# A change to a kernel

A Trainium2 kernel in raw Bass. Each change is traced through the code before it is run; then its result is given, and at the end why.

## The inputs

From the reference program:

~~~python
D_MODEL = 1024
BATCH = 1
SEQ = 512
DEPTH = 1
HEAD_DIM = 64
FOX_HEADS = 8
SB_HEADS = 4
POOL_GROUPS = 4
POOL_WINDOWS = (2, 4, 8, 16)
POOL_GROUP_DIM = 64
FOX_W = FOX_HEADS * HEAD_DIM
SB_W = SB_HEADS * HEAD_DIM
POOL_W = POOL_GROUPS * POOL_GROUP_DIM
D_MIX = FOX_W + POOL_W + SB_W
Q_BLOCK = 128
EPS = 1e-6
NEG = -1e30
IN_SPLITS = (
    FOX_W, FOX_W, FOX_W, FOX_W,
    FOX_HEADS,
    POOL_W, POOL_W,
    SB_W, SB_W, SB_W, SB_W,
)
D_IN = sum(IN_SPLITS)
DEPTH_2 = 2
N_A_LAYERS = DEPTH_2 // 2
N_B_LAYERS = DEPTH_2 - N_A_LAYERS
M_HEADS = 4
M_DV = D_MODEL // M_HEADS
M_DK = M_DV // 2
M_CHUNK = 64
GATE_CAP = 15.0
M_QK_W = M_HEADS * M_DK
M_V_W = M_HEADS * M_DV
M_IN_COLS = 2 * M_QK_W + 2 * M_V_W + 2 * M_HEADS
M_SPLITS = [M_QK_W, 2 * M_QK_W, 2 * M_QK_W + M_V_W, 2 * M_QK_W + 2 * M_V_W, 2 * M_QK_W + 2 * M_V_W + M_HEADS]
A_HEAD_DIM = 64
A_Q_HEADS = D_MODEL // A_HEAD_DIM
A_KV_HEADS = 4
A_GROUP = A_Q_HEADS // A_KV_HEADS
WINDOW = 128
PLE_DIM = 256
def setup_inputs(seed=0):
    out = dict(first_inputs(seed))
    for name, value in second_inputs(seed + 1).items():
        if name != "x":
            out[name + "_2"] = value
    return out
def setup_inputs(seed=0):
    import zlib
    import numpy as np
    out = dict(_drawn_inputs(seed))
    spreads = {}
    factors = {'norm_g': 4.388,
     'q_norm_g': 31.036,
     'k_norm_g': 26.308,
     'pool_scale': 22.882,
     'a_b_igate_2': 200.0,
     'a_head_norm_g_2': 200.0,
     'kv_b_2': 8.0,
     'b_b_q_2': 47.857,
     'b_sinks_2': 8.0,
     'b_b_o_2': 4.247,
     'ple_b_gate_2': 8.0,
     'a_b_fgate_2': 8.0}
    for name, (base, spread) in spreads.items():
        noise = np.random.default_rng([zlib.crc32(name.encode()), seed]).standard_normal(out[name].shape)
        drawn = base * np.exp(spread * noise) if base else spread * noise
        out[name] = __import__('jax').numpy.asarray(drawn.astype(out[name].dtype))
    for name, factor in factors.items():
        out[name] = (out[name] * factor).astype(out[name].dtype)
    return out
~~~

## The kernel

This version passes the check below. Parts that the changes do not touch are left out, as marked.

~~~python
from contextlib import ExitStack
import numpy as np
import concourse.bass as bass
from concourse import mybir
F32 = mybir.dt.float32
F32R = mybir.dt.float32r
I32 = mybir.dt.int32
BF16 = mybir.dt.bfloat16
ACT = mybir.ActivationFunctionType
ALU = mybir.AluOpType
P = 128
T = 512
NT = T // P
D = 1024
KD = D // P
D_FF = 4 * D
HALF_FF = D_FF // 2 // P
HD = 64
FOX_HEADS, SB_HEADS, POOL_GROUPS = 8, 4, 4
M_HEADS, M_DK, M_DV = 4, 128, 256
Q_HEADS, KV_HEADS = 16, 4
# ... lines 22 to 30 left out
ACC = 4
# ... lines 32 to 42 left out
        self.first, self.tiles, self.per_tile, self.reader = first, tiles, per_tile, reader
# ... lines 44 to 46 left out
        self.before = act_before if reader == "act" else dve_before
def plan():
    out, block, act, dve = {}, 0, 0, 0
    for name, tiles, per_tile, reader in PHASES:
# ... lines 51 to 56 left out
def constant_columns():
# ... lines 58 to 86 left out
    at, cols = {}, []
    for name, a in parts.items():
        a = np.asarray(a, np.float32)
        at[name] = (sum(x.shape[1] for x in cols), a.shape[1])
        cols.append(a)
    return at, np.ascontiguousarray(np.concatenate(cols, 1))
CONST_AT, CONSTANTS = constant_columns()
# ... lines 94 to 97 left out
PARAM_AT = {}
for _name, _width in PARAM_WIDTHS:
    PARAM_AT[_name] = (sum(w for _, w in PARAM_AT.values()), _width)
N_PARAMS = sum(w for _, w in PARAM_WIDTHS)
Q_ORDER = [(2 * g + half) * 4 + j for g in range(2) for j in range(4) for half in range(2)]
# ... lines 103 to 116 left out
def early(i, n):
    return isinstance(i, int) and i < n
def build(nc, x, weights, constants, params, positions, ple_in, out, stop=None, probe=None):
    with ExitStack() as ctx:
# ... lines 121 to 125 left out
        A_hi = sb("A_hi", [P, KD, T], F32R)
# ... lines 127 to 131 left out
        PARAM = sb("PARAM", [P, N_PARAMS])
        SUM, SQSUM = sb("SUM", [P, T]), sb("SQSUM", [P, T])
        SQ = sb("SQ", [P, 2, T])
        MEAN, RSTD = sb("MEAN", [P, T]), sb("RSTD", [P, T])
        COS, SIN = sb("COS", [P, T]), sb("SIN", [P, T])
        MIX = sb("MIX", [P, 2, T])
        SMALL = sb("SMALL", [P, 64])
        GK = sb("GK", [P, 2])
        EPS_COL = sb("EPS_COL", [P, 2])
        HOLD, HOLD_ACT = sb("HOLD", [1, 1 + W_SLOTS]), sb("HOLD_ACT", [1, 9])
        IDENT_B, FOX_MASK_B = sb("IDENT_B", [P, P], BF16), sb("FOX_MASK_B", [P, P], BF16)
# ... lines 143 to 148 left out
        with ExitStack() as part:
            QK = sb("QK", [P, 8, T], F32, part)
# ... lines 151 to 154 left out
            with ExitStack() as sub:
# ... lines 156 to 159 left out
                STAGE_Q, STAGE_K = sb("STAGE_Q", [P, T], F32, sub), sb("STAGE_K", [P, T], F32, sub)
                PR, PT = sb("PR", [P, 2, T], F32, sub), sb("PT", [P, 2, T], F32, sub)
                O_T = sb("O_T", [P, NT, P], F32, sub)
# ... lines 163 to 165 left out
            with ExitStack() as sub:
                SP_T = sb("SP_T", [P, NT, T], F32, sub)
                SB_TMP = sb("SB_TMP", [P, 2, T], F32, sub)
                ATT = sb("ATT", [P, NT, T], F32, sub)
        with ExitStack() as part:
# ... lines 171 to 180 left out
            with ExitStack() as sub:
                MK = sb("MK", [P, T], F32, sub)
                DEC = sb("DEC", [P, NT, T], F32, sub)
                DIAG = sb("DIAG", [P, NT, P], F32, sub)
        with ExitStack() as part:
            QK3 = sb("QK3", [P, 10, T], F32, part)
            V3 = sb("V3", [P, NT, 2, P], F32, part)
            RAWQ, ROT = sb("RAWQ", [P, 2, T], F32, part), sb("ROT", [P, T], F32, part)
            STAGE_Q3 = sb("STAGE_Q3", [P, T], F32, part)
            PR3, PT3 = sb("PR3", [P, 2, T], F32, part), sb("PT3", [P, 2, T], F32, part)
            O_T3 = sb("O_T3", [P, NT, P], F32, part)
# ... lines 192 to 198 left out
        PS = ctx.enter_context(nc.psum_tensor("PS", [P, 8, T], F32))
        def const(name, width=None, row=slice(None), skip=0):
            at, full = CONST_AT[name]
            return CONST[row, at + skip:at + skip + (width or full)]
        def param(name, i=0, rows=slice(None)):
            at = PARAM_AT[name][0]
# ... lines 205 to 211 left out
        a_hi, a_lo = sem("a_hi"), sem("a_lo")
# ... lines 213 to 221 left out
        mix_ready = sem("mix_ready")
# ... lines 223 to 229 left out
        sb_scored, sb_soft, sb_sp1, sb_sp, sb_summed, sb_att, sb_weighed = (
            sem("sb_" + n) for n in ("scored", "soft", "sp1", "sp", "summed", "att", "weighed"))
# ... lines 232 to 234 left out
        m_staged, m_scored, m_diag, m_dec, m_w, m_weighed, m_h, m_aggr, m_sd, m_normed, m_turned = (
            sem("m_" + n) for n in ("staged", "scored", "diag", "dec", "w", "weighed", "h", "aggr", "sd", "normed", "turned"))
        rope_swapped, roped = sem("rope_swapped"), sem("roped")
        class Attention:
            def __init__(self, name):
                self.staged = sem(name + "_staged")
                self.scored = sem(name + "_scored")
                self.scores_read = sem(name + "_scores_read")
                self.maxed = sem(name + "_maxed")
                self.exped = sem(name + "_exped")
# ... lines 245 to 247 left out
                self.o_read = sem(name + "_o_read")
                self.pair_turned = sem(name + "_pair_turned")
        FOX, SWA = Attention("fox"), Attention("swa")
        def fox_keys(i):
# ... lines 252 to 258 stand in the diff
            return bass.ds(p * 2 + (at + h), 1)
        H2F = MQK[:].rearrange("p a t -> p (a t)").rearrange("p (h i c) -> p h i c", h=M_HEADS, i=NT)
        class Own:
            def __init__(self, eng, s):
# ... lines 263 to 267 left out
            def wait(self):
                n = self.n
                if self.loop is not None:
                    n = self.start + (self.n - self.start) + self.loop * self.per
                self.eng.wait_ge(self.s, n)
            def enter(self, loop, per):
                self.loop, self.start, self.per = loop, self.n, per
            def leave(self, rounds):
                assert self.n - self.start == self.per, (self.n - self.start, self.per)
                self.n = self.start + rounds * self.per
                self.loop = None
        A_STAGE = {n: i for i, n in enumerate(["norm", "mixed1", "x1", "mixed2", "ln0", "ln1", "ple0", "mixed3",
# ... lines 280 to 282 left out
        def _(sp):
            sp.dma_start(X[:], x).then_inc(x_in, 16)
            sp.dma_start(CONST[:], constants).then_inc(c_in, 16)
            sp.dma_start(PARAM[:], params).then_inc(c_in, 16)
# ... lines 287 to 315 left out
        def _(pe):
            def product(phase, hi, lo, ready, ready_at, tiles_k=KD, beside=None):
# ... lines 318 to 322 left out
                def tile(i, j):
                    bank = j % ACC
                    if not early(i, ACC):
                        pe.wait_ge(sums_read[ph.reader], ph.before + i - ACC + 1)
                    for b in range(per):
                        slot = (ph.first + j * per + b) % W_SLOTS
                        pe.wait_ge(w_lo, i * per + (ph.first + b + 1))
                        for k in range(KD):
# ... lines 331 to 334 left out
                            first, last = kk == 0, kk == per * KD - 1
# ... lines 336 to 346 left out
            def turn_values(phase, at):
                ph = PLAN[phase]
                def turn(i):
                    pe.wait_ge(by_act, ph.before + i + 1)
                    if i >= 2:
                        pe.wait_ge(v_ready, at + i - 1)
                    for t in range(NT):
                        mm = pe.transpose(PS[:, beside_bank(i), t * P:t * P + P], SQ[:, i % 2, t * P:t * P + P],
                                          const("ident"))
                    mm.then_inc(turned, 1)
                return turn
            def angles():
                pe.wait_ge(c_in, 32)
                pe.wait_ge(pos_float, 1)
                pe.matmul(PS[:, 6, :], const("one", row=slice(0, 1)), POS_F[:], start=True, stop=True).then_inc(pos_wide, 1)
            def first_norm():
                pe.wait_ge(sq_added, KD)
                pe.matmul(PS[:, 5, :], const("mean"), SQSUM[:], start=True, stop=True).then_inc(stats_done, 1)
            def head_norm(i):
# ... lines 366 to 368 left out
                pe.matmul(PS[:, beside_bank(i), :], const("head_mean"), SQ[:, i % 2, :], start=True,
                          stop=True).then_inc(qk_ms, 1)
            def spread_rows(rows, n, ready, ready_at, spread, used, banks):
                pe.wait_ge(ready, ready_at)
                for h in range(n):
                    if h >= len(banks):
                        pe.wait_ge(used, h - len(banks) + 1)
                    pe.matmul(PS[:, banks[h % len(banks)], :], const("select", P, slice(0, rows.shape[0]), h * P), rows,
# ... lines 377 to 391 stand in the diff
                        if log_gates is not None:
                            pe.matmul(PS[:, bank, 0:width], ONE_B[:], log_gates(p, h)[:, 0:width], start=False, stop=False)
                        mw = mask.shape[1] if width >= mask.shape[1] else width
                        mm = pe.matmul(PS[:, bank, width - mw:width], IDENT_B[:], mask[:, mask.shape[1] - mw:], start=False,
                                       stop=True)
                        mm.then_inc(S.scored, 1)
                    def transposes(n):
                        first, width = keys(n % NT)
                        pe.wait_ge(S.exped, u(n) + 1)
                        if not early(u(n), 2):
                            pe.wait_ge(S.turned_read, u(n) - 1)
                        for j in range(width // P):
                            mm = pe.transpose(PS[:, 6 + n % 2, j * P:j * P + P], PR_[:, n % 2, j * P:j * P + P],
                                              const("ident"))
                        mm.then_inc(S.turned, 1)
                    def weigh(n):
                        h, i = n // NT, n % NT
                        first, width = keys(i)
                        pe.wait_ge(S.turned_read, u(n) + 1)
                        if not early(u(n), 2):
                            pe.wait_ge(S.o_read, u(n) - 1)
                        for j in range(width // P):
                            mm = pe.matmul(PS[:, n % 2, 0:HD], PT_[:, n % 2, j * P:j * P + P],
                                           values(p, first // P + j, h), start=j == 0, stop=(j + 1) * P == width)
# ... lines 416 to 432 stand in the diff
                    pe.wait_ge(pooled, c + 1)
                    at = PARAM_AT["w_pool"][0] + c * P
                    pe.matmul(PS[:, 3, :], PARAM[:, at:at + P], POOLED[:], start=True, stop=True).then_inc(pool_done, 1)
            def stick_breaking():
                for h in range(SB_HEADS):
                    c, half = h // 2, slice(h % 2 * HD, h % 2 * HD + HD)
# ... lines 439 to 444 left out
                    for j in range(NT):
                        width = T - j * P
                        pe.matmul(PS[:, j, 0:width], const("minus_later"), SP_T[:, j, 0:width], start=False,
                                  stop=True, skip_group_check=True)
                        for i in range(j + 1, NT):
                            pe.matmul(PS[:, j, (i - j) * P:width], const("minus_one"), SP_T[:, i, 0:T - i * P],
                                      start=False, stop=True, skip_group_check=True)
                        pe.matmul(PS[:, j, 0:P], const("ident"), const("before_add"), start=False, stop=True,
                                  skip_group_check=True).then_inc(sb_summed, 1)
                    for j in range(NT):
                        pe.wait_ge(sb_att, NT * h + j + 1)
                        mm = pe.matmul(PS[half, 4 + c, j * P:T], V1[:, j, 4 + c, half], ATT[:, j, 0:T - j * P],
                                       start=j == 0, stop=j == NT - 1, skip_group_check=True)
                    mm.then_inc(sb_weighed, 1)
            def matrix_memory():
                pe.wait_ge(m_rows, 1)
                for t in range(NT):
                    for r in range(2):
                        mm = pe.transpose(PS[:, 6, (t * 2 + r) * M_HEADS:(t * 2 + r + 1) * M_HEADS],
                                          ROWS[:, r * 3, t * P:t * P + P], const("ident", M_HEADS, slice(0, M_HEADS)))
                mm.then_inc(m_cols_turned, 1)
                spread_rows(ROWS[:, 2, :], M_HEADS, m_rows, 1, m_spread, m_spread_read, (4, 5))
                def head(h, round_, first=False):
# ... lines 468 to 473 left out
                    for i in range(NT):
# ... lines 475 to 477 left out
                        for j in range(i + 1):
                            mm = pe.matmul(PS[:, 4 + i, 0:M_DV + 1], DEC[:, j, (i - j) * P:(i - j + 1) * P],
# ... lines 480 to 486 left out
                for f in range(KD):
                    if f >= 2:
                        pe.wait_ge(mix_ready, 2 * KD + f - 1)
                    for t in range(NT):
                        h, c = f // 2, f % 2
                        mm = pe.transpose(PS[:, 4 + f % 2, t * P:t * P + P],
# ... lines 493 to 506 left out
            def embed(l):
# ... lines 508 to 511 left out
                for i in range(KD):
# ... lines 513 to 517 left out
                    for k in range(2):
                        w = slice((quarter * 2 + k) * P, (quarter * 2 + k + 1) * P)
# ... lines 520 to 522 left out
                        mm = pe.matmul(PS[:, i % ACC, :], W_hi[:, slot, w], P_lo[:, k, :], start=False, stop=k == 1)
                    if quarter == 3:
                        mm.then_inc(block_done, 1)
                    else:
                        mm.then_inc(proj_part, 1)
            def rope_swap(i):
# ... lines 529 to 532 left out
                pe.matmul(PS[:, beside_bank(i), :], const("rope"), RAWQ[:, i % 2, :], start=True,
# ... lines 534 to 539 left out
            from_a("v1", "norm", turn_values("v1", 0))
            from_a("silu1", "norm")
            pair = softmax_attention(FOX, fox_keys, (PR, PT, O_T, STAGE_Q, STAGE_K),
                                     lambda p, j, h: V1[:, j, p, h * HD:h * HD + HD], FOX_MASK_B,
                                     lambda p, h: NEG_C[:, p * 2 + h, :])
# ... lines 545 to 553 stand in the diff
            from_a("out1", "mixed1")
            from_a("gates2", "x1")
            from_a("qk2", "x1")
            from_a("v2", "x1", turn_values("v2", 6))
            from_a("o2", "x1")
# ... lines 559 to 564 left out
            embed(0)
            from_a("rope3", "ple0", rope_swap)
            pe.wait_ge(roped, 10)
            from_a("v3", "ple0", turn_values("v3", 14))
            pe.wait_ge(v_ready, 16)
# ... lines 570 to 578 stand in the diff
            embed(1)
        @block.scalar
        def _(act):
            own = Own(act, act_own)
            held = [0]
            def sums(phase, step):
                ph = PLAN[phase]
                def tile(i, j):
                    act.wait_ge(block_done, (i + 1) * int(ph.per_tile) + ph.first)
                    step(i, PS[:, j % ACC, :], ph.before + i)
                grouped(act, ph.tiles, tile, ACC)
            def split(source, k, stage, ready, at):
                act.wait_ge(ready, at)
                act.activation(A_hi[:, k, :], source, ACT.Copy).then_inc(a_hi, 1)
            def hold():
                at = held[0] = held[0] % 8 + 1
                act.activation(HOLD_ACT[:, at:at + 1], HOLD_ACT[:, 0:1], ACT.Copy)
            def log_one_plus_exp(dst, src):
                own(act.activation(dst, src, ACT.Abs))
                own.wait()
                own(act.activation(dst, dst, ACT.Exp, scale=-1.0))
                own.wait()
                return act.activation(dst, dst, ACT.Ln, bias=1.0)
# ... lines 602 to 620 left out
            def head_sd(i):
# ... lines 622 to 624 left out
                act.activation(MIX[:, i % 2, :], PS[:, 4 + i % 2, :], ACT.Sqrt, bias=EPS_COL[:, 0:1]).then_inc(qk_sd, 1)
            def fox_qk(i, bank, at):
                act.activation(QK[:, i, :], bank, ACT.Copy).then_inc(by_act, 1)
                act.wait_ge(by_act, at + 1)
                if i >= 2:
                    act.wait_ge(qk_ms, i - 1)
                act.activation(SQ[:, i % 2, :], QK[:, i, :], ACT.Square).then_inc(qk_sq, 1)
                if i:
                    head_sd(i - 1)
            def read_spread(dst, n, spread, used, banks):
                for h in range(n):
                    act.wait_ge(spread, h + 1)
                    act.activation(dst[:, h, :], PS[:, banks[h % len(banks)], :], ACT.Copy).then_inc(used, 1)
            def sb_pool(i, bank, at):
                if i < 2:
                    act.activation(SBQK[:, i, :], bank, ACT.Copy, scale=QK_SCALE).then_inc(by_act, 1)
                elif i < 4:
                    act.activation(SBQK[:, i, :], bank, ACT.Copy).then_inc(by_act, 1)
                else:
                    act.activation(PX[:, i - 4, PAD:], bank, ACT.Copy).then_inc(by_act, 1)
            def values(at_v, bias=False):
                def step(i, bank, at):
                    if i >= 2:
                        act.wait_ge(turned, at_v + i - 1)
                    if bias:
                        act.activation(SQ[:, i % 2, :], bank, ACT.Identity, bias=param("b_v", i)).then_inc(by_act, 1)
                    else:
                        act.activation(SQ[:, i % 2, :], bank, ACT.Copy).then_inc(by_act, 1)
                return step
            def into(dst, func, bias=None):
                def step(i, bank, at):
# ... lines 656 to 664 stand in the diff
                        _, width = keys(n % NT)
                        act.wait_ge(S.turned, u(n) + 1)
# ... lines 667 to 693 stand in the diff
                    for j in range(NT):
                        width = T - j * P
                        act.wait_ge(sb_scored, NT * h + j + 1)
                        if NT * h + j >= 2:
                            act.wait_ge(sb_sp1, NT * h + j - 1)
                        tmp = SB_TMP[:, j % 2, 0:width]
                        log_one_plus_exp(tmp, PS[:, j, 0:width]).then_inc(sb_soft, 1)
                    for j in range(NT):
                        width = T - j * P
# ... lines 703 to 705 left out
                        act.activation(ATT[:, j, 0:width], PS[:, j, 0:width], ACT.Exp).then_inc(sb_att, 1)
                    if h % 2:
                        c = h // 2
                        split(MIX[:, c, :], 6 + c, 1, mix_ready, 8 + 6 + c + 1)
            def memory_gates(i, bank, at):
                act.activation(MG[:, 0, :], bank[0:36], ACT.Identity, bias=param("b_gates", 0, slice(0, 36))).then_inc(by_act, 1)
                act.wait_ge(by_act, at + 1)
                act.activation(MG[:, 1, :], MG[:, 0, :], ACT.Tanh, scale=1.0 / CAP).then_inc(m_tanh, 1)
                act.wait_ge(m_capped, 1)
                fg = slice(32, 32 + M_HEADS)
                log_one_plus_exp(MG[fg, 0, :], MG[fg, 2, :]).then_inc(m_soft, 1)
                act.wait_ge(m_log_f, 1)
                act.activation(ROWS[:, 3, :], MG[fg, 1, :], ACT.Copy).then_inc(m_shifted, 1)
            def matrix_memory():
# ... lines 720 to 722 left out
                act.activation(MCOL[:, :, 1, :], cols[:, :, 1, :], ACT.Exp, scale=-1.0).then_inc(m_cols, 1)
                act.wait_ge(m_cols, 1)
                read_spread(NEG_M, M_HEADS, m_spread, m_spread_read, (4, 5))
                def head(h, first=False):
# ... lines 727 to 732 left out
                    for j in range(NT):
# ... lines 734 to 737 left out
                        if j + 1 < NT:
                            act.activation(DEC[:, j, P:T - j * P], NEG_M[:, h, (j + 1) * P:T], ACT.Exp,
                                           bias=u).then_inc(m_dec, 1)
# ... lines 741 to 744 left out
                act.activation(SMALL[:, 16:32].rearrange("p (h i) -> p h i", h=M_HEADS), AGGR[:, :, :, 1], ACT.Sqrt,
                               bias=EPS_COL[:, 1:2]).then_inc(m_sd, 1)
# ... lines 747 to 762 left out
            def mlp(l):
                for half, letter in enumerate("ab"):
                    base = HALF_FF * (2 * l + half)
                    def hidden(i, bank, at):
# ... lines 767 to 772 left out
                        act.activation(H_hi[:, i, :], SQR[:, slot, :], ACT.Copy).then_inc(h_hi, 1)
                    ph = PLAN[f"up{l}{letter}"]
                    at_j = [0]
                    def tile(i, j):
                        at_j[0] = j
                        act.wait_ge(block_done, i + (ph.first + 1))
# ... lines 779 to 781 left out
            def embed(l):
# ... lines 783 to 786 left out
                act.activation(P_hi[:], SQ[:], ACT.Copy).then_inc(p_hi, 1)
# ... lines 788 to 794 left out
            def rope(i, bank, at):
                if i >= 2:
                    act.wait_ge(roped, i - 1)
                act.activation(RAWQ[:, i % 2, :], bank, ACT.Identity, bias=param("b_rope", i)).then_inc(by_act, 1)
# ... lines 799 to 802 left out
            head_sd(7)
            act.wait_ge(fox_rows, 3)
            for part in range(3):
                act.dma_start(NEG_C[part:part + 1, :, :], FF_PART[:, part, :]).then_inc(fox_gates_in, 16)
# ... lines 807 to 818 stand in the diff
            act.wait_ge(block_done, PLAN["out1"].last)
            for k in range(KD):
                split(X[:, k, :], k, 2, by_dve, PLAN["out1"].before + k + 1)
            sums("gates2", memory_gates)
            sums("qk2", into(lambda i: MQK[:, 2 * i if i < M_HEADS else 2 * (i - M_HEADS) + 1, :], ACT.Copy))
# ... lines 824 to 826 left out
            squares("out2", 0)
            layer_norm(0, "mix_g0", "mix_b0", "ln0")
            mlp(0)
            embed(0)
# ... lines 831 to 842 stand in the diff
            embed(1)
            act.wait_ge(out_done, 16 * KD)
        @block.vector
        def _(dve):
            own = Own(dve, dve_own)
            def low_part(k, stage_at, source):
                dve.wait_ge(a_hi, k + (stage_at + 1))
                dve.tensor_tensor(A_lo[:, k, :], source, A_hi[:, k, :].bitcast(F32), ALU.subtract).then_inc(a_lo, 1)
# ... lines 851 to 858 left out
            def angles():
# ... lines 860 to 867 left out
                own(dve.tensor_scalar(ANG[:], PS[:, 6, :], const("inv_freq"), None, ALU.mult))
                own.wait()
                own(dve.tensor_scalar(TURN[:], ANG[:], 1.0 / two_pi, magic, ALU.mult, ALU.add))
                own.wait()
                own(dve.tensor_scalar(TURN[:], TURN[:], magic, None, ALU.subtract))
                own.wait()
# ... lines 874 to 893 left out
            def first_norm():
# ... lines 895 to 899 left out
                for k in range(KD):
                    mix_slot(k, 0)
                    dve.scalar_tensor_tensor(out=MIX[:, k % 2, :], in0=X[:, k, :], scalar=param("norm_g", k), in1=RSTD[:],
                                             op0=ALU.mult, op1=ALU.mult).then_inc(mix_ready, 1)
# ... lines 904 to 909 left out
            def fox_gates():
# ... lines 911 to 913 left out
                own.wait()
                own(running_sum(FF[:, 1, :], FF[:, 2, :]))
                own.wait()
                own(dve.tensor_scalar(FF[:, 0, :], FF[:, 1, :], -1.0, None, ALU.mult))
                own.wait()
                for part in range(3):
                    dve.tensor_copy(FF_PART[:, part, :], FF[:, 0, :]).then_inc(fox_rows, 1)
                    if part < 2:
                        dve.wait_ge(fox_rows, part + 1)
                        own(dve.tensor_tensor(FF[:, 0, :], FF[:, 0, :], FF_PART[:, part, :], ALU.subtract))
                        own.wait()
            def fox_qk():
                for i in range(8):
                    dve.wait_ge(qk_sd, i + 1)
                    own(dve.reciprocal(MIX[:, i % 2, :], MIX[:, i % 2, :]))
                    own.wait()
                    g = GK[:, 0:1] if i < 4 else param("k_norm_g")
                    dve.scalar_tensor_tensor(out=QK[:, i, :], in0=QK[:, i, :], scalar=g, in1=MIX[:, i % 2, :],
                                             op0=ALU.mult, op1=ALU.mult).then_inc(qk_normed, 1)
            def store_values(at_v, n, dst):
                for i in range(n):
# ... lines 935 to 941 stand in the diff
                        h, i = n // NT, n % NT
                        dve.wait_ge(S.weighed, u(n) + 1)
                        total = SMALL[:, 4 + n % 4:5 + n % 4]
                        if sinks:
                            own(dve.tensor_tensor(total, total, SMALL[:, 8 + n % 4:9 + n % 4], ALU.add))
                            own.wait()
                        own(dve.reciprocal(SMALL[:, 14 + n % 2:15 + n % 2], total))
                        own.wait()
                        dve.tensor_scalar(O_[:, i, h * HD:h * HD + HD], PS[:, n % 2, 0:HD], SMALL[:, 14 + n % 2:15 + n % 2],
                                          None, ALU.mult).then_inc(S.o_read, 1)
# ... lines 952 to 958 stand in the diff
                            dve.tensor_scalar(SMALL[:, n % 4:n % 4 + 1], SMALL[:, 12 + n % 2:13 + n % 2],
                                              sinks(p, n // NT), -1.0, ALU.max, ALU.mult).then_inc(S.maxed, 1)
# ... lines 961 to 970 stand in the diff
                        dve.tensor_tensor(MIX[:, 0, :], PS[:, 2, :], gate(p), ALU.mult).then_inc(mix_ready, 1)
# ... lines 972 to 977 stand in the diff
                for c in range(2):
                    src, dst = PX[:, c, :], 0
                    steps = POOL_WINDOWS[2 * c + 1].bit_length() - 1
                    for s in range(steps):
                        rows = slice(HD, P) if s == steps - 1 else slice(0, P)
                        own.wait()
# ... lines 984 to 986 left out
                    own.wait()
# ... lines 988 to 990 left out
                    own(dve.tensor_scalar(POOLED[0:HD, :], WIN[0:HD, narrow, PAD:], const("inv_window", 1, slice(0, HD), c),
                                          None, ALU.mult))
                    own(dve.tensor_scalar(POOLED[HD:P, :], WIN[HD:P, wide, PAD:], const("inv_window", 1, slice(HD, P), c),
                                          None, ALU.mult))
                    own.wait()
                    own(dve.tensor_tensor(POOLED[:, 0:PAD], POOLED[:, 0:PAD], const("count_fix", PAD, skip=c * PAD), ALU.mult))
                    own.wait()
# ... lines 998 to 1000 left out
                    dve.scalar_tensor_tensor(out=MIX[:, c, :], in0=PS[:, 3, :], scalar=param("pool_scale", c),
                                             in1=G1[:, 4 + c, :], op0=ALU.mult, op1=ALU.mult).then_inc(mix_ready, 1)
                    low_part(4 + c, 8, MIX[:, c, :])
            def stick_breaking():
                for h in range(SB_HEADS):
                    for j in range(NT):
                        width = T - j * P
                        dve.wait_ge(sb_soft, NT * h + j + 1)
                        dve.scalar_tensor_tensor(out=SP_T[:, j, 0:width], in0=PS[:, j, 0:width], scalar=0.0,
                                                 in1=SB_TMP[:, j % 2, 0:width], op0=ALU.max, op1=ALU.add).then_inc(sb_sp1, 1)
# ... lines 1011 to 1113 left out
            def matrix_memory():
# ... lines 1115 to 1160 left out
                for f in range(KD):
                    dve.wait_ge(m_turned, f + 1)
                    mix_slot(f, 24)
                    dve.scalar_tensor_tensor(out=MIX[:, f % 2, :], in0=PS[:, 4 + f % 2, :], scalar=param("head_g", f),
                                             in1=O2[:, f, :], op0=ALU.mult, op1=ALU.mult).then_inc(mix_ready, 1)
                    if f:
                        low_part(f - 1, 24, MIX[:, (f - 1) % 2, :])
                low_part(KD - 1, 24, MIX[:, (KD - 1) % 2, :])
            def rope():
                ph = PLAN["rope3"]
                for i in range(10):
                    s = 1.0 if i < 2 else QK_SCALE
                    dve.wait_ge(rope_swapped, i + 1)
                    own(dve.scalar_tensor_tensor(out=QK3[:, i, :], in0=RAWQ[:, i % 2, :], scalar=s, in1=COS[:],
# ... lines 1175 to 1179 left out
                    own.wait()
                    dve.tensor_tensor(QK3[:, i, :], QK3[:, i, :], ROT[:], ALU.add).then_inc(roped, 1)
            prepare()
            dve.wait_ge(c_in, 32)
            dve.tensor_copy(IDENT_B[:], const("ident"))
            dve.tensor_copy(FOX_MASK_B[:], const("fox_mask"))
            dve.tensor_copy(BAND_MASK_B[:], const("band_mask"))
            dve.tensor_copy(ONE_B[:], const("one", P, slice(0, 3)))
            own(dve.tensor_scalar(GK[:, 0:1], param("q_norm_g"), QK_SCALE, None, ALU.mult))
            angles()
            first_norm()
            fox_gates()
            fox_qk()
# ... lines 1193 to 1203 stand in the diff
            for k in range(KD):
                low_part(k, KD * A_STAGE["x1"], X[:, k, :])
            memory_gates()
            store_values(6, 8, lambda i: V2[:, :, i // 2, i % 2 * P:i % 2 * P + P])
            matrix_memory()
            residual("out2", 0, ALPHA)
            layer_norm(0, KD * A_STAGE["ln0"])
            mlp(0)
            layer_norm(1, KD * A_STAGE["ln1"])
            embed(0)
# ... lines 1214 to 1227 stand in the diff
            layer_norm(3, KD * A_STAGE["ln3"])
            embed(1)
def _blocks(w):
    k, m = w.shape
# ... lines 1232 to 1237 left out
def lay_out(a):
# ... lines 1239 to 1262 left out
    def col(v, at=0):
# ... lines 1264 to 1272 left out
    sinks = np.broadcast_to(a["b_sinks_2"][0][np.array(Q_ORDER)][None, :], (P, Q_HEADS))
# ... lines 1274 to 1309 left out
~~~

## The check

Each version is built for the chip and then run in the instruction-level simulator with its race detector on. The run must end, and the outputs must be finite and agree with the reference within bounds. A version can fail by a data race, a semaphore race, a deadlock, NaN or inf, wrong values, a read of memory that it has not written, or a refusal by the build. The simulator fills memory that was never written with NaN and refuses most reads of bytes that still belong to an earlier tile.

## Change 1, to the kernel above

~~~diff
--- before.py
+++ after.py
@@ -252,7 +252,10 @@
             return 0, (i + 1) * P
         def swa_keys(i):
             return (0, P) if i == 0 else ((i - 1) * P, 2 * P)
-        def sink_at(p, h, g):
+        def sinks_at(p):
+            at = PARAM_AT["sinks"][0]
+            return slice(at + 2 * p, at + 2 * p + 2) if isinstance(p, int) else bass.ds(p * 2 + at, 2)
+        def sink_at(p, h):
             at = PARAM_AT["sinks"][0]
             if isinstance(p, int):
                 return slice(at + 2 * p + h, at + 2 * p + h + 1)
@@ -377,15 +380,20 @@
                               start=True, stop=True).then_inc(spread, 1)
             def softmax_attention(S, keys, stage, values, mask, log_gates=None):
                 PR_, PT_, O_, Q_, K_ = stage
-                def pair(p, k_tile, stages):
+                def turn_outputs(p):
+                    pe.wait_ge(S.o_read, p * 8 + 8)
+                    for t in range(NT):
+                        mm = pe.transpose(PS[:, 2, t * P:t * P + P], O_[:, t, :], const("ident"))
+                    mm.then_inc(S.pair_turned, 1)
+                def pair(p, k_tile, stages, first=False):
                     def u(n):
                         return p * 8 + n
                     def scores(n):
                         h, i = n // NT, n % NT
                         first, width = keys(i)
-                        bank = 4 + n % 2
-                        if not early(u(n), 2):
-                            pe.wait_ge(S.exped, u(n) - 1)
+                        bank = 3 + n % 3
+                        if n >= 3:
+                            pe.wait_ge(S.exped, u(n) - 2)
                         half = slice(h * HD, h * HD + HD)
                         pe.matmul(PS[:, bank, 0:width], Q_[half, i * P:i * P + P], k_tile[half, first:first + width],
                                   start=True, stop=False)
@@ -416,17 +424,17 @@
                         mm.then_inc(S.weighed, 1)
                     pe.wait_ge(S.staged, stages)
                     scores(0)
+                    scores(1)
                     for n in range(8):
-                        if n + 1 < 8:
-                            scores(n + 1)
+                        if n + 2 < 8:
+                            scores(n + 2)
                         transposes(n)
                         if n:
                             weigh(n - 1)
+                        if n == 1 and not first:
+                            turn_outputs(p - 1)
                     weigh(7)
-                    pe.wait_ge(S.o_read, u(8))
-                    for t in range(NT):
-                        mm = pe.transpose(PS[:, 2, t * P:t * P + P], O_[:, t, :], const("ident"))
-                    mm.then_inc(S.pair_turned, 1)
+                pair.turn_outputs = turn_outputs
                 return pair
             def pool_product():
                 for c in range(2):
@@ -545,9 +553,10 @@
             pe.wait_ge(fox_gates_in, 48)
             pe.wait_ge(v_ready, 6)
             pe.wait_ge(by_act, PLAN["silu1"].act_before + 8)
-            pair(0, STAGE_K, 2)
+            pair(0, STAGE_K, 2, first=True)
             with pe.Fori(1, 4) as p:
                 pair(p, STAGE_K, p * 2 + 2)
+            pair.turn_outputs(3)
             pool_product()
             pe.wait_ge(a_lo, KD * 1 + 6)
             stick_breaking()
@@ -570,9 +579,10 @@
             for g in range(2):
                 pair = softmax_attention(SWA, swa_keys, (PR3, PT3, O_T3, STAGE_Q3, None),
                                          lambda p, j, h: V3[:, j, g, h * HD:h * HD + HD], BAND_MASK_B)
-                pair(4 * g, QK3[:, g, :], 4 * g + 1)
+                pair(4 * g, QK3[:, g, :], 4 * g + 1, first=g == 0)
                 with pe.Fori(4 * g + 1, 4 * g + 4) as p:
                     pair(p, QK3[:, g, :], p + 1)
+            pair.turn_outputs(7)
             from_a("out3", "mixed3")
             layer_stats(2)
             mlp(1)
@@ -656,9 +666,20 @@
                     b = {} if bias is None else {"bias": param(bias, i)}
                     act.activation(dst(i), bank, func, **b).then_inc(by_act, 1)
                 return step
-            def softmax_attention(S, keys, stage, tiles, mixed_at, a_at, sinks):
+            def softmax_attention(S, keys, stage, mixed_at, sinks=None):
                 PR_, PT_, Q_, K_ = stage
-                def pair(p, stage_key=None, first=False):
+                def place(p, query, key=None, first=False):
+                    if not first:
+                        act.wait_ge(S.scored, p * 8)
+                        hold()
+                    act.activation(Q_[:], query, ACT.Copy).then_inc(S.staged, 1)
+                    if key is not None:
+                        act.activation(K_[:], key, ACT.Copy).then_inc(S.staged, 1)
+                def mixed(p):
+                    act.wait_ge(mix_ready, p + (mixed_at + 1))
+                    hold()
+                    act.activation(A_hi[:, p, :], MIX[:, 0, :], ACT.Copy).then_inc(a_hi, 1)
+                def pair(p, place_next=None, first=False):
                     def u(n):
                         return p * 8 + n
                     def copy(n):
@@ -667,27 +688,29 @@
                         if not early(u(n), 2):
                             act.wait_ge(S.weighed, u(n) - 1)
                         act.activation(PT_[:, n % 2, 0:width], PS[:, 6 + n % 2, 0:width], ACT.Copy).then_inc(S.turned_read, 1)
-                    if not first:
-                        act.wait_ge(S.scored, u(0))
-                        hold()
-                    act.activation(Q_[:], tiles(p), ACT.Copy).then_inc(S.staged, 1)
-                    if stage_key is not None:
-                        act.activation(K_[:], stage_key, ACT.Copy).then_inc(S.staged, 1)
+                    if sinks:
+                        if not first:
+                            act.wait_ge(S.o_read, u(0) - 2)
+                            hold()
+                        own(act.activation(SMALL[:, 40:42], sinks(p), ACT.Copy))
+                        own.wait()
                     for n in range(8):
                         _, width = keys(n % NT)
                         act.wait_ge(S.maxed, u(n) + 1)
                         neg_max = SMALL[:, n % 4:n % 4 + 1]
                         if sinks:
-                            hold()
-                            act.activation(SMALL[:, 8 + n % 4:9 + n % 4], sinks(p, n // NT), ACT.Exp, bias=neg_max)
-                        act.activation(PR_[:, n % 2, 0:width], PS[:, 4 + n % 2, 0:width], ACT.Exp, bias=neg_max,
+                            act.activation(SMALL[:, 8 + n % 4:9 + n % 4], SMALL[:, 40 + n // NT:41 + n // NT], ACT.Exp,
+                                           bias=neg_max)
+                        act.activation(PR_[:, n % 2, 0:width], PS[:, 3 + n % 3, 0:width], ACT.Exp, bias=neg_max,
                                        accum_out=SMALL[:, 4 + n % 4:5 + n % 4]).then_inc(S.exped, 1)
                         if n:
                             copy(n - 1)
+                        if n == 3 and not first:
+                            mixed(p - 1)
+                        if n == 6 and place_next:
+                            place_next(p + 1)
                     copy(7)
-                    act.wait_ge(mix_ready, p + (mixed_at + 1))
-                    hold()
-                    act.activation(A_hi[:, p, :], MIX[:, 0, :], ACT.Copy).then_inc(a_hi, 1)
+                pair.place, pair.mixed = place, mixed
                 return pair
             def stick_breaking():
                 for h in range(SB_HEADS):
@@ -807,12 +830,16 @@
             sums("sbpool1", sb_pool)
             sums("v1", values(0))
             sums("silu1", into(lambda i: G1[:, i, :], ACT.Silu))
-            pair = softmax_attention(FOX, fox_keys, (PR, PT, STAGE_Q, STAGE_K), lambda p: QK[:, p, :], 8, 8, None)
+            pair = softmax_attention(FOX, fox_keys, (PR, PT, STAGE_Q, STAGE_K), 8)
             act.wait_ge(qk_normed, 8)
             act.wait_ge(fox_gates_in, 48)
-            pair(0, QK[:, 4, :], True)
-            with act.Fori(1, 4) as p:
-                pair(p, QK[:, p + 4, :])
+            place = lambda p: pair.place(p, QK[:, p, :], QK[:, p + 4, :])
+            pair.place(0, QK[:, 0, :], QK[:, 4, :], first=True)
+            pair(0, place, first=True)
+            with act.Fori(1, 3) as p:
+                pair(p, place)
+            pair(3)
+            pair.mixed(3)
             for c in range(2):
                 split(MIX[:, c, :], 4 + c, 1, mix_ready, 8 + 4 + c + 1)
             stick_breaking()
@@ -831,12 +858,14 @@
             sums("rope3", rope)
             sums("v3", values(14, True))
             act.wait_ge(roped, 10)
-            for g in range(2):
-                pair = softmax_attention(SWA, swa_keys, (PR3, PT3, STAGE_Q3, None), lambda p: QK3[:, p + 2, :], 24, 24,
-                                         lambda p, h: PARAM[:, sink_at(p, h, g)])
-                pair(4 * g, None, g == 0)
-                with act.Fori(4 * g + 1, 4 * g + 4) as p:
-                    pair(p)
+            pair = softmax_attention(SWA, swa_keys, (PR3, PT3, STAGE_Q3, None), 24, lambda p: PARAM[:, sinks_at(p)])
+            place = lambda p: pair.place(p, QK3[:, p + 2, :])
+            pair.place(0, QK3[:, 2, :], first=True)
+            pair(0, place, first=True)
+            with act.Fori(1, 7) as p:
+                pair(p, place)
+            pair(7)
+            pair.mixed(7)
             squares("out3", 2)
             layer_norm(2, "mix_g1", "mix_b1", "ln2")
             mlp(1)
@@ -935,7 +964,7 @@
                     dve.wait_ge(turned, at_v + i + 1)
                     dve.tensor_copy(dst(i), PS[:, 4 + i % 2, :].rearrange("p (t f) -> p t f", t=NT)).then_inc(v_ready, 1)
             def softmax_attention(S, keys, O_, a_at, sinks, gate):
-                def pair(p):
+                def pair(p, first_pair=False):
                     def u(n):
                         return p * 8 + n
                     def finish(n):
@@ -952,7 +981,7 @@
                     for n in range(8):
                         first, width = keys(n % NT)
                         dve.wait_ge(S.scored, u(n) + 1)
-                        dve.tensor_reduce(SMALL[:, 12 + n % 2:13 + n % 2], PS[:, 4 + n % 2, 0:width],
+                        dve.tensor_reduce(SMALL[:, 12 + n % 2:13 + n % 2], PS[:, 3 + n % 3, 0:width],
                                           mybir.AxisListType.X, ALU.max).then_inc(S.scores_read, 1)
                         dve.wait_ge(S.scores_read, u(n) + 1)
                         if sinks:
@@ -961,10 +990,13 @@
                         else:
                             dve.tensor_scalar(SMALL[:, n % 4:n % 4 + 1], SMALL[:, 12 + n % 2:13 + n % 2],
                                               -1.0, None, ALU.mult).then_inc(S.maxed, 1)
-                        if n >= 2:
-                            finish(n - 2)
-                    finish(6)
-                    finish(7)
+                        if n == 2 and not first_pair:
+                            mixed(p - 1)
+                        if n >= 3:
+                            finish(n - 3)
+                    for n in (5, 6, 7):
+                        finish(n)
+                def mixed(p):
                     dve.wait_ge(a_lo, p + a_at)
                     dve.wait_ge(S.pair_turned, p + 1)
                     if gate:
@@ -972,6 +1004,7 @@
                     else:
                         dve.tensor_copy(MIX[:, 0, :], PS[:, 2, :]).then_inc(mix_ready, 1)
                     low_part(p, a_at, MIX[:, 0, :])
+                pair.mixed = mixed
                 return pair
             def pool():
                 own(dve.memset(WIN[:, :, 0:PAD], 0.0))
@@ -1193,11 +1226,12 @@
             store_values(0, 6, lambda i: V1[:, :, i, :])
             pair = softmax_attention(FOX, fox_keys, O_T, 8, None, lambda p: G1[:, p, :])
             dve.wait_ge(by_act, PLAN["silu1"].act_before + 8)
-            pair(0)
+            pair(0, True)
             with dve.Fori(1, 4) as p:
                 own.enter(p - 1, 8)
                 pair(p)
                 own.leave(3)
+            pair.mixed(3)
             pool()
             stick_breaking()
             residual("out1")
@@ -1214,14 +1248,14 @@
             dve.wait_ge(angle_done, 1)
             rope()
             store_values(14, 2, lambda i: V3[:, :, i, :])
-            for g in range(2):
-                pair = softmax_attention(SWA, swa_keys, O_T3, KD * A_STAGE["mixed3"],
-                                         lambda p, h: PARAM[:, sink_at(p, h, g)], None)
-                pair(4 * g)
-                with dve.Fori(4 * g + 1, 4 * g + 4) as p:
-                    own.enter(p - (4 * g + 1), 16)
-                    pair(p)
-                    own.leave(3)
+            pair = softmax_attention(SWA, swa_keys, O_T3, KD * A_STAGE["mixed3"], lambda p, h: PARAM[:, sink_at(p, h)],
+                                     None)
+            pair(0, True)
+            with dve.Fori(1, 8) as p:
+                own.enter(p - 1, 16)
+                pair(p)
+                own.leave(7)
+            pair.mixed(7)
             residual("out3", 2, ALPHA, "b_o")
             layer_norm(2, KD * A_STAGE["ln2"])
             mlp(1)
~~~

### Trace

1. The diff, in order.
- `sinks_at(p)` slices two sink columns, and `sink_at` loses `g`.
- PE: `turn_outputs(p)` is split out (bank 2, `o_read`, `pair_turned`). Scores move from banks 4–5 to banks 3–5, with a wait on `exped` at `u(n) - 2` for n ≥ 3.
- PE loop: scores run two ahead, and `turn_outputs(p - 1)` comes at n == 1.
- PE callers: `first=True`, with a last `turn_outputs(3)` or `turn_outputs(7)`.
- ACT: `place` (Q_, K_, `staged`) moves to n == 6, `mixed(p - 1)` (A_hi, `a_hi`) moves to n == 3, and sinks go to SMALL 40:42.
- ACT callers: Fori(1, 3) for FOX and Fori(1, 7) for SWA.
- DVE: the reduce reads bank 3 + n%3, `finish` lags by three, and `mixed(p - 1)` comes at n == 2.
- DVE callers: `first_pair`, Fori(1, 4) for FOX, Fori(1, 8) for SWA, and a tail `mixed`.

2. Score banks. Units 0..7 use banks 3,4,5,3,4,5,3,4. For n=3 in pair 0 the wait is `exped >= 1`, so unit 0 has left bank 3. For n=7 the wait is `exped >= 6`, so unit 4 has left bank 4. At the start of pair 1, units 0, 1 and 2 have no wait of their own. `transposes(7)` of pair 0 already waited for `exped >= 8`, which comes after every exp and, through `maxed`, after every reduce. The banks are free. Before FOX, bank 3 belonged to silu1 tiles, and `pe.wait_ge(by_act, PLAN["silu1"].act_before + 8)` covers ACT's reads of them.

3. Does `first` get shadowed on PE? `first, width = keys(i)` is local to the nested `scores`, `transposes` and `weigh`. The test `if n == 1 and not first` sits in the body of `pair` and sees the parameter. No clash.

4. Pair 0 by hand (p = 0, no `mixed`). PE: scores 0, 1, 2, then transposes(0) on `exped >= 1`. DVE gives maxed 1, 2, 3. ACT runs exp(0), then exp(1) and copy(0) on `turned >= 1`. PE n=1: scores(3) on exped 1, transposes(1) on exped 2, weigh(0) on `turned_read >= 1`. DVE n=3: finish(0) on `weighed >= 1`. At the end, weigh(7) needs `o_read >= 6`, which finish(5) supplies in the DVE tail, itself needing only `weighed >= 6`. Pair 0 drains.

5. `place(1)` at ACT n == 6 waits for `scored >= 8`. PE issues scores(7) in its iteration n=5, needing `exped >= 6`, which ACT has already given. So Q_ and K_ are overwritten only after their last reader, and `staged` becomes 4, as pair 1 asks with `p * 2 + 2`.

6. SMALL slots. ACT's exp(n) writes total slot 4 + n%4, last read by finish(n-4). DVE runs that in iteration n-1, ahead of maxed(n), for which ACT waits. The neg_max slot at n=4 was last read by exp(0), and scores(4) waited for exped 2 before DVE sees `scored`. Both reuses are ordered.

7. O_T in pair 1. DVE `mixed(0)` waits for `pair_turned >= 1` at n == 2, while finish(0) writes O_T only at n == 3. PE's `turn_outputs(0)` at n == 1 needs `o_read >= 8`, already reached. Its predecessors scores(3), transposes(1) and weigh(0) need exped 9 and 10 and turned_read 9, all reachable with maxed 9 and 10. So `pair_turned` reaches 1 and DVE gets past that wait.

8. What follows inside DVE `mixed(0)` in pair 1? It writes MIX[:, 0, :] and increments `mix_ready`, then calls `low_part(p, a_at, MIX[:, 0, :])` with k = 0 and stage_at = 8. `low_part` opens with `dve.wait_ge(a_hi, k + (stage_at + 1))`, that is `a_hi >= 9`. The eight tiles of the norm stage account for 8, consistent with a_at = 8 and with the pool halves waiting at 8 + 4 + c + 1. The ninth increment must be ACT's `act.activation(A_hi[:, p, :], MIX[:, 0, :], ACT.Copy).then_inc(a_hi, 1)` for pair 0.

9. Where does ACT issue that? Only in `mixed(p - 1)`, under `if n == 3 and not first`, after the top of iteration n = 3: `act.wait_ge(S.maxed, u(n) + 1)`. With p = 1, u(3) + 1 = 12.

10. How far has `maxed` got? Pair 0 gave 8. In pair 1 DVE has done n = 0, 1, 2, giving 11. The twelfth comes from DVE's iteration n = 3, placed after `if n == 2 and not first_pair: mixed(p - 1)`. DVE is strict FIFO and its stream stands inside `low_part` at the wait for `a_hi >= 9`.

11. Can anything break the circle? ACT has no earlier route to `a_hi`: in pair 1 its iterations n = 0..2 do exps and copies only, and the pool `split` calls come after `pair.mixed(3)`. PE does not increment `maxed` or `a_hi`. DVE waits for a_hi 9, ACT waits for maxed 12, and each increment lies behind the other's wait. The removed layout put ACT's A_hi copy after `copy(7)` and DVE's `low_part` after `finish(7)`, with no further `maxed` needed between, so this cycle is new.

12. PE in that state: scores(4) and transposes(2) can run, since exp(2) has maxed 11. transposes(3) needs exped 12 and stops too. All three engines stand still.

13. The rest, briefly. DVE own counts are 8 per FOX pair (one reciprocal per finish) and 16 for SWA, matching `own.enter`. Bank 2 is rewritten by `turn_outputs(p)` only after `o_read` 8p + 8, which follows `mixed(p-1)` on the FIFO DVE queue. SWA has the same n == 2 against n == 3 placement, and is never reached.

14. Weighing. The banks, Q_/K_ staging, O_T and SMALL reuse are ordered by printed waits. The circle of steps 8–11 does not depend on timing and is met in the first looped FOX pair, before any output. The forecast is a deadlock between the Vector and Scalar engines.

Verdict before the run: it deadlocks (chance of passing: 3 in 100).

### Result

The version deadlocked.

~~~text
DeadlockException: Deadlock detected!
simulate(): machine quiescent with 9 timeline(s) still parked — deadlock:
  Core 0: DVE waits for ACT, ACT waits for DVE.
  The program has branches, so an instruction said to be still to come may never run.
  Core 0: DVE is stuck at I-10977 (FusedRegOps, just before kernel.py:879): a_hi (Sem112) is 8 and must be >= 9. ACT I-7222 (Activation, kernel.py:681) would add 1, but comes 6 instructions after I-7206, where ACT is stuck; 65 more instructions would add to it.
  Core 0: ACT is stuck at I-7206 (Activation, kernel.py:704): fox_maxed (Sem183) is 11 and must be >= 12. DVE I-8891 (TensorScalarPtr, kernel.py:991) adds 1 on each pass of its loop, and DVE is stuck in that loop at I-10977; 7 more instructions would add to it.
  Core 0: PL is stuck at I-134 (TensorTensor, kernel.py:303): block_done (Sem109) is 29 and must be >= 30. PE I-1491 (Matmult, kernel.py:341) would add 1, but comes 178 instructions after I-1222, where PE is stuck; 176 more instructions would add to it.
  Core 0: SP is stuck at I-10900 (FusedRegOps, just before kernel.py:294): w_lo (Sem108) is 33 and must be >= 34. PL I-129 (TensorTensor, kernel.py:306) adds 1 on each pass of its loop, and PL is stuck in that loop at I-134; 5 more instructions would add to it.
  Co
~~~

## Trying a fix

Steps 8 to 11 found it: `a_hi` 8 against 9 holds DVE, `fox_maxed` 11 against 12 holds ACT. PE, PL and SP only follow; the message is cut after "Co". ACT's `mixed` must precede its fourth `maxed` wait. Separately, ACT's new `own` in the SWA loop lacks `enter`/`leave`, so its wait count stays static.

~~~diff
--- before.py
+++ after.py
@@ -706,5 +706,5 @@
                         if n:
                             copy(n - 1)
-                        if n == 3 and not first:
+                        if n == 2 and not first:
                             mixed(p - 1)
                         if n == 6 and place_next:
@@ -864,5 +864,7 @@
             pair(0, place, first=True)
             with act.Fori(1, 7) as p:
+                own.enter(p - 1, 1)
                 pair(p, place)
+                own.leave(6)
             pair(7)
             pair.mixed(7)
~~~

At n == 2 ACT needs only `maxed` 11, and its `copy(1)` needs `transposes(1)`, which PE issues before `turn_outputs(0)`. DVE then raises `mix_ready`, ACT raises `a_hi` to 9, and `low_part` passes. In SWA each looped pair makes one `own` increment, so `per` is 1 over six rounds. The risks left are the columns 40:42 of SMALL against left-out lines, and the hidden body of `Own`. A pass is likely. Chance of passing: 82 in 100.

The patched version passed the check.

The run confirms that the two hunks together pass; neither was run alone, so the `own` hunk is not proven needed, and nothing was run on a chip. The cycle is cured, not hidden. ACT gives up `exp(3)` ahead of its `mix_ready` wait. The cause's "must precede its fourth `maxed` wait" is too strong: DVE could instead issue its fourth `maxed` before waiting in `low_part`. The forecast's risk over SMALL 40:42 rested on left-out lines.

## Why change 1 failed

The deciding rule comes from the code: the increment that each engine waited for stood, in program order, behind the wait at which the other engine was stopped. Before the change, ACT's copy into A_hi and DVE's `low_part` both came after all eight `maxed` increments of their pair, so neither side needed a further one.

The second rule is in `Own.wait`. Only with `loop` set does it add `self.loop * self.per`; without `enter` a wait traced once in a loop asks every trip for the same count, and without `leave` the count stays too low after the loop. That fault showed in no run.

The Trainium skill's page on debugging hangs names unsatisfiable semaphore waits as a cause of kernel hangs, so a chip would hang on the cycle as well (not run).

The trace in hindsight. The forecast was right, and steps 8 to 11 decided it. Step 2 is false at "For n=7 the wait is `exped >= 6`": `u(n) - 2` gives 5, which still covers unit 4. Step 5 repeats it in "needing `exped >= 6`"; the value is 5. Neither touches the verdict. Step 13 counted only DVE's `own` values. It missed ACT's new `own.wait()` inside `act.Fori(1, 7)`, traced without `own.enter`, so later trips wait for a count already reached. The patched version adds `own.enter(p - 1, 1)` and `own.leave(6)`; that fault alone was not run. The failing run stopped too early to test what the trace said of the write of O_T in pair 1; the patched version keeps the lines for banks, SMALL and O_T unchanged and passed the check.

To carry over. When a software pipeline moves one engine's half of a handshake into an iteration, write each half's iteration index beside the waits that precede it on both engines, and check that neither half needs an increment that the other issues only later. Any self-wait added inside a hardware loop, on a semaphore that keeps rising, also needs its per-trip count.
